# A change to a kernel

A Trainium2 kernel in raw Bass. Each change is traced through the code before it is run; then its result is given, and at the end why.

## The inputs

From the reference program:

~~~python
D_MODEL = 1024
BATCH = 1
SEQ = 1024
DEPTH = 1
DEC_BATCH = 1
DEC_SEQ = 256
PAST_LEN = 128
D_MIX = D_MODEL
HEAD_DIM = 64
D_ATTN = D_MIX // 2
N_HEADS = D_ATTN // HEAD_DIM
N_KV_HEADS = 2
Q_PER_KV = N_HEADS // N_KV_HEADS
D_KV = N_KV_HEADS * HEAD_DIM
D_CONV = D_MIX - D_ATTN
CONV_WIDTH = 31
CONV_PAD = CONV_WIDTH // 2
D_IN = D_ATTN + 2 * D_KV + 2 * D_CONV
N_EXPERTS = 16
CAPACITY_FACTOR = 2
D_EXPERT = D_MODEL
GRID_W = 64
ROPE_THETA = 10000.0
ROPE_AXIS_DIM = HEAD_DIM // 2
Q_BLOCK = 128
EPS = 1e-6
kernel_name = "hybrid_conformer_axialgqa_ec_moe_encoder"
_drawn_inputs = setup_inputs
def setup_inputs(seed: int = 0) -> dict:
    key = jax.random.key(seed)
    ks = jax.random.split(key, 24)
    f32 = jnp.float32
    nrm = lambda k, shape, sc: jax.random.normal(k, shape, f32) * sc
    D = D_MODEL
    return {
        "x_prompt": nrm(ks[0], (BATCH, SEQ, D), 1.0),
        "x_sample": nrm(ks[1], (DEC_BATCH, DEC_SEQ, D), 1.0),
        "c_prompt": nrm(ks[2], (BATCH, D), 1.0),
        "c_sample": nrm(ks[3], (DEC_BATCH, D), 1.0),
        "ada_w": nrm(ks[4], (DEPTH, D, 6 * D), 0.5 * D ** -0.5),
        "ada_b": nrm(ks[5], (DEPTH, 6 * D), 0.02),
        "norm_mix": 1.0 + nrm(ks[6], (DEPTH, D), 0.05),
        "w_in": nrm(ks[7], (DEPTH, D, D_IN), D ** -0.5),
        "q_norm": 1.0 + nrm(ks[8], (DEPTH, HEAD_DIM), 0.05),
        "k_norm": 1.0 + nrm(ks[9], (DEPTH, HEAD_DIM), 0.05),
        "conv_w": nrm(ks[10], (DEPTH, CONV_WIDTH, 1, D_CONV), CONV_WIDTH ** -0.5),
        "conv_b": nrm(ks[11], (DEPTH, D_CONV), 0.02),
        "conv_ln_g": 1.0 + nrm(ks[12], (DEPTH, D_CONV), 0.05),
        "conv_ln_b": nrm(ks[13], (DEPTH, D_CONV), 0.02),
        "w_out": nrm(ks[14], (DEPTH, D_MIX, D), D_MIX ** -0.5),
        "norm_ffn": 1.0 + nrm(ks[15], (DEPTH, D), 0.05),
        "w_router": nrm(ks[16], (DEPTH, D, N_EXPERTS), D ** -0.5),
        "w_gate": nrm(ks[17], (DEPTH, N_EXPERTS, D, D_EXPERT), D ** -0.5),
        "w_up": nrm(ks[18], (DEPTH, N_EXPERTS, D, D_EXPERT), D ** -0.5),
        "w_down": nrm(ks[19], (DEPTH, N_EXPERTS, D_EXPERT, D), D_EXPERT ** -0.5),
    }
def setup_inputs(seed=0):
    import zlib
    import numpy as np
    out = dict(_drawn_inputs(seed))
    spreads = {}
    factors = {'ada_b': 3.94,
     'norm_mix': 6.786,
     'q_norm': 8.0,
     'k_norm': 8.0,
     'conv_b': 8.0,
     'conv_ln_g': 7.046,
     'conv_ln_b': 8.0,
     'norm_ffn': 5.212}
    for name, (base, spread) in spreads.items():
        noise = np.random.default_rng([zlib.crc32(name.encode()), seed]).standard_normal(out[name].shape)
        drawn = base * np.exp(spread * noise) if base else spread * noise
        out[name] = __import__('jax').numpy.asarray(drawn.astype(out[name].dtype))
    for name, factor in factors.items():
        out[name] = (out[name] * factor).astype(out[name].dtype)
    return out
~~~

## The kernel

This version passes the check below. Parts that the changes do not touch are left out, as marked.

~~~python
from contextlib import ExitStack
import numpy as np
import concourse.bass as bass
from concourse import mybir
F32 = mybir.dt.float32
F32R = mybir.dt.float32r
U32 = mybir.dt.uint32
ACT = mybir.ActivationFunctionType
ALU = mybir.AluOpType
AX = mybir.AxisListType
P = 128
D = 1024
KC = D // P
SP_TOK, SS_TOK = 1024, 256
TOK = SP_TOK + SS_TOK
NT = TOK // P
NPAIR = NT // 2
HD = 64
NH = 8
NKV = 2
QPK = NH // NKV
DA = NH * HD
DKV = NKV * HD
DC = D - DA
CC = DC // P
TAPS = 31
PAD = TAPS // 2
D_IN = DA + 2 * DKV + 2 * DC
NQKV = DA + 2 * DKV
NE = 16
CAP_P = 2 * SP_TOK // NE
CAP_S = 2 * SS_TOK // NE
# ... lines 33 to 38 left out
A_ROW = A_LEN + 4
# ... lines 40 to 43 left out
SHIFT1, SCALE1, GATE1, SHIFT2, SCALE2, GATE2 = (i * KC for i in range(6))
ADA_BLOCK = 512
ADA_FIRST = 2 * D // ADA_BLOCK
ADA_BLOCKS = 6 * D // ADA_BLOCK
ROW_C, ROW_NMIX, ROW_NFFN, ROW_CB, ROW_LG, ROW_LB, ROW_AB = 0, 16, 24, 32, 36, 40, 44
ROWS = ROW_AB + 48
def encoder_layer(nc, x_p, x_s, c_p, c_s, ada_w, ada_b, norm_mix, w_in, q_norm, k_norm, conv_w, conv_b,
# ... lines 51 to 56 left out
    Z1 = small + 16384
# ... lines 58 to 60 left out
    def put(name, shape, dt, offset):
        return nc.alloc_sbuf_tensor_at(name, shape, dt, offset=offset)
# ... lines 63 to 68 left out
    ident = keep("ident", [P, P])
# ... lines 70 to 73 left out
    mod = keep("mod", [P, 6 * KC, 2])
    a1 = keep("a1", [P, KC, 2])
# ... lines 76 to 95 left out
    assert at["small"] + 8192 <= Z1, at["small"] + 8192 - Z1
    x_in = put("x_in", [P, 2, D], F32, Z1)
    h_t = put("h_t", [P, 2, KC, 2 * P], F32, Z1 + 8192)
    w_in_sb = put("w_in_sb", [P, KC, D_IN], F32, Z1 + 24576)
    ada = [put(f"ada{i}", [P, KC, ADA_BLOCK], F32, Z2 + 16384 * i) for i in range(3)]
    rows = put("rows", [ROWS, P], F32, Z3)
    taps_row = put("taps_row", [TAPS, DC], F32, Z3 + 512)
    gains = put("gains", [P, 2, HD], F32, Z3 + 2560)
    ngains = put("ngains", [P, 2, HD], F32, Z3 + 3072)
    cos_sb = put("cos_sb", [P, 8, HD // 2], F32, Z1 + 16384)
    sin_sb = put("sin_sb", [P, 8, HD // 2], F32, Z1 + 17408)
    q_st = put("q_st", [P, NT, NH, P], F32R, Z2)
    k_hi = put("k_hi", [P, NKV, TOK], F32R, Z2 + 40960)
    k_lo = put("k_lo", [P, NKV, TOK], F32R, Z2 + 51200)
    v_one = put("v_one", [P, NT, NKV, HD + 1], F32, Z2 + 61440)
    a_t = put("a_t", [P, CC, A_ROW], F32, Z2 + 71680)
    junk = put("junk", [P, D], F32, Z3 + 4096)
    qk = [put(f"qk{i}", [P, 10, HD], F32, Z3 + 8192 + 2560 * i) for i in range(2)]
    sq = put("sq", [P, 10, HD], F32, Z3 + 13312)
# ... lines 115 to 121 stand in the diff
    probs = put("probs", [P, 2, SP_TOK], F32, Z1 + 32768)
    probs_t = put("probs_t", [P, KC, QPK, P], F32, Z1 + 40960)
    mix_t = put("mix_t", [P, CC, TOK], F32, Z1 + 57344)
    q_now = put("q_now", [P, 2, P], F32R, Z1 + 77824)
    out_rows = put("out_rows", [P, QPK, HD], F32, Z1 + 78848)
    rsum = put("rsum", [P, QPK, 1], F32, Z1 + 79872)
    sq_c = put("sq_c", [P, CC, 512], F32, Z1 + 32768)
    rt_c = put("rt_c", [P, 512], F32, Z1 + 40960)
    rs_c = put("rs_c", [P, 512], F32, Z1 + 43008)
    x_again = put("x_again", [P, 2, D], F32, Z1 + 32768)
    x1 = put("x1", [P, 2, D], F32, Z1 + 40960)
    xn2 = put("xn2", [P, 2, D], F32, Z1 + 49152)
    h2_t = put("h2_t", [P, 2, KC, 2 * P], F32, Z2 + 65536)
    logits_t = put("logits_t", [NE, TOK], F32, Z2 + 81920)
    aff = put("aff", [P, NT, NE], F32, Z3)
# ... lines 137 to 146 left out
    down_w_sb = put("down_w_sb", [P, NS, KC, MC], F32, Z1)
    xg_p = put("xg_p", [CAP_P, D], F32, Z1 + 32768)
    xg_s = put("xg_s", [CAP_S, D], F32, Z1 + 36864)
    ye_p = put("ye_p", [CAP_P, D], F32, Z1 + 40960)
    ye_s = put("ye_s", [CAP_S, D], F32, Z1 + 45056)
    xe_t = put("xe_t", [P, KC, CAP], F32, Z1 + 49152)
    hid = put("hid", [P, KC, CAP], F32, Z1 + 54272)
    y_t = put("y_t", [P, KC, CAP], F32, Z1 + 59392)
    sil = put("sil", [P, 2, CAP], F32, Z1 + 64512)
    with ExitStack() as ctx:
        two = [ctx.enter_context(nc.psum_tensor(f"banks{2 * i}", [P, 2, 512], F32)) for i in range(4)]
        def bank(k):
            return two[k // 2][:, k % 2, :]
        def sem(name):
            return ctx.enter_context(nc.semaphore(name))
# ... lines 162 to 168 stand in the diff
        x_loaded = sem("x_loaded")
        ident_made = sem("ident_made")
        fills_made = sem("fills_made")
        cols_turned = sem("cols_turned")
        cols_ready = sem("cols_ready")
        silu_ready = sem("silu_ready")
        rows_ready = sem("rows_ready")
        rows_copied = sem("rows_copied")
        rows_turned = sem("rows_turned")
# ... lines 178 to 186 left out
        t_ready = [sem(f"t_ready{i}") for i in range(2)]
        t_free = [sem(f"t_free{i}") for i in range(2)]
        u_ready = sem("u_ready")
        sig_ready = sem("sig_ready")
        u_gated = sem("u_gated")
        qkv_ready = sem("qkv_ready")
# ... lines 193 to 201 left out
        high_ready = sem("high_ready")
# ... lines 203 to 205 left out
        conv_done = [sem(f"conv_done{c}") for c in range(CC)]
# ... lines 207 to 266 left out
        y_turned = sem("y_turned")
        ye_ready = sem("ye_ready")
        scattered = sem("scattered")
        ye_free = sem("ye_free")
        act_steps = sem("act_steps")
        pool_steps = sem("pool_steps")
        turn_at = {}
        n_turns = [0]
        def order(key, uses):
# ... lines 276 to 287 stand in the diff
        def x_rows(p):
            src = x_s[0] if group(p) else x_p[0, 2 * P * p:2 * P * (p + 1), :]
            return src.rearrange("(a q) d -> q a d", q=P)
        def a_cols(p):
            return A_SAMPLE if group(p) else A_PROMPT + 2 * P * p
        def attention_phases():
            n = 0
            for j in range(NKV):
                for t0, nt in ((0, SP_TOK // P), (SP_TOK // P, SS_TOK // P)):
# ... lines 297 to 317 left out
        def _(sp):
            for r, src, n in ((ROW_C, c_p[0], KC), (ROW_C + KC, c_s[0], KC), (ROW_NMIX, norm_mix[0], KC),
                              (ROW_NFFN, norm_ffn[0], KC), (ROW_CB, conv_b[0], CC), (ROW_LG, ln_g[0], CC),
                              (ROW_LB, ln_b[0], CC), (ROW_AB, ada_b[0], 6 * KC)):
                sp.dma_start(rows[r:r + n, :], src.rearrange("(k q) -> k q", q=P)).then_inc(rows_loaded, 16)
            sp.dma_start(taps_row[:, :], conv_w[0, :, 0, :]).then_inc(rows_loaded, 16)
            sp.dma_start(x_in[:, :, :], x_rows(0)).then_inc(x_loaded, 16)
            ada_view = ada_w[0].rearrange("(k q) (b n) -> b q k n", q=P, n=ADA_BLOCK)
            for b in range(ADA_FIRST):
                if b >= 3:
                    sp.wait_ge(rows_ready, b - 2)
                sp.dma_start(ada[b % 3][:, :, :], ada_view[b]).then_inc(ada_loaded[b % 3], 16)
                if b == 0:
                    sp.dma_start(gains[:, 0, :], q_norm[0].partition_broadcast(P)).then_inc(gains_loaded, 16)
                    sp.dma_start(gains[:, 1, :], k_norm[0].partition_broadcast(P)).then_inc(gains_loaded, 16)
                    sp.dma_start(cos_sb[:, :, :], rope_cos.rearrange("(t q) i -> q t i", q=P)).then_inc(gains_loaded, 16)
                    sp.dma_start(sin_sb[:, :, :], rope_sin.rearrange("(t q) i -> q t i", q=P)).then_inc(gains_loaded, 16)
            w_view = w_in[0].rearrange("(k q) n -> q k n", q=P)
            sp.dma_start(w_in_sb[:, :, NQKV:], w_view[:, :, NQKV:]).then_inc(wu_loaded, 16)
            sp.dma_start(w_in_sb[:, :, 0:NQKV], w_view[:, :, 0:NQKV]).then_inc(wqkv_loaded, 16)
            sp.dma_start(router[:, :, :], w_router[0].rearrange("(k q) e -> q k e", q=P)).then_inc(router_loaded, 16)
            for p in range(1, NPAIR):
# ... lines 340 to 351 stand in the diff
            down_view = w_down[0].rearrange("e (k q) (s n) -> e s q k n", q=P, n=MC)
            for p in range(NPAIR):
                if p == 0:
                    sp.wait_ge(conv_out, 3 * CC)
                    sp.wait_ge(out_copied, STEPS + 1)
                else:
                    sp.wait_ge(x1_ready, 2 * p)
                sp.dma_start(x_again[:, :, :], x_rows(p)).then_inc(x_reloaded, 16)
                if p == 0:
                    for s in range(NS):
                        sp.dma_start(gate_w_sb[:, s], gate_view[0, s]).then_inc(gate_w_loaded[s], 16)
                        sp.dma_start(up_w_sb[:, s], up_view[0, s]).then_inc(up_w_loaded[s], 16)
                for a in range(2):
                    q = 2 * p + a
                    dst_y = y_s[0] if group(p) else y_p[0, 2 * P * p:2 * P * (p + 1)]
                    dst_n = xn_s if group(p) else xn_p[2 * P * p:2 * P * (p + 1)]
                    sp.wait_ge(x1_ready, q + 1)
                    sp.dma_start(dst_y[P * a:P * (a + 1), :], x1[:, a, :]).then_inc(y_stored[a], 16)
                    sp.wait_ge(xn2_ready, q + 1)
                    sp.dma_start(dst_n[P * a:P * (a + 1), :], xn2[:, a, :]).then_inc(xn_stored[a], 16)
            sp.wait_ge(mix_ready, NT)
            for s in range(NS):
                sp.dma_start(down_w_sb[:, s], down_view[0, s]).then_inc(down_w_loaded[s], 16)
            with sp.Fori(1, NE) as e:
                for s in range(NS):
                    m = 2 * s + 1
                    sp.wait_ge(gate_ready, (e - 1) * KC + m + 1)
                    sp.dma_start(gate_w_sb[:, s], gate_view[e, s]).then_inc(gate_w_loaded[s], 16)
                    sp.wait_ge(up_ready, (e - 1) * KC + m + 1)
                    sp.dma_start(up_w_sb[:, s], up_view[e, s]).then_inc(up_w_loaded[s], 16)
                for s in range(NS):
                    m = 2 * s + 1
                    sp.wait_ge(down_ready, (e - 1) * KC + m + 1)
                    sp.dma_start(down_w_sb[:, s], down_view[e, s]).then_inc(down_w_loaded[s], 16)
        @block.gpsimd
        def _(pool):
            pool.memset(ident[:, :], 0.0).then_inc(ident_made, 1)
# ... lines 389 to 393 left out
            pool.memset(a_t[:, :, 0:A_PROMPT], 0.0).then_inc(fills_made, 1)
            pool.memset(a_t[:, :, A_PROMPT + SP_TOK:A_SAMPLE], 0.0).then_inc(fills_made, 1)
            pool.memset(a_t[:, :, A_SAMPLE + SS_TOK:A_ROW], 0.0).then_inc(fills_made, 1)
            pool.memset(v_one[:, :, :, HD:HD + 1], 1.0).then_inc(fills_made, 1)
            for q in range(NT):
# ... lines 399 to 402 left out
                pool.tensor_tensor(sq[:, :, :], qk[a][:, :, :], qk[a][:, :, :], ALU.mult).then_inc(sq_ready, 1)
# ... lines 404 to 412 left out
            for n in (n_turns[0] - 2, n_turns[0] - 1):
                pool.wait_ge(t_free[n % 2], n // 2 + 1)
            pool.wait_ge(rows_ready, ADA_BLOCKS)
            def copy_q(n, h, t, head):
                if n is not None:
                    pool.wait_ge(scores_ready, n - 1)
                pool.tensor_copy(q_now[:, h % 2, :], q_st[:, t, head, :]).then_inc(q_copied, 1)
# ... lines 420 to 434 left out
            for q in range(NT):
# ... lines 436 to 438 left out
                pool.tensor_tensor(x1[:, a, :], x1[:, a, :], x_again[:, a, :], ALU.add).then_inc(x1_ready, 1)
# ... lines 440 to 448 left out
            for a in range(2):
                pool.wait_ge(xn_stored[a], 16 * NPAIR)
                pool.wait_ge(y_stored[a], 16 * NPAIR)
            pool.sem_inc(ye_free, 1)
            fetch(0, 2)
            def expert(e, more):
# ... lines 455 to 462 left out
                pool.indirect_dma_start(y_p[0], bass.IndirectOffsetOnAxis(i_now[:, 2:3], axis=0), ye_p[:, :], None,
                                        compute_op=ALU.add).then_inc(scattered, 16)
                pool.indirect_dma_start(y_s[0], bass.IndirectOffsetOnAxis(i_now[0:CAP_S, 3:4], axis=0), ye_s[:, :], None,
                                        compute_op=ALU.add).then_inc(scattered, 16)
# ... lines 467 to 472 left out
        def _(act):
            act.wait_ge(cols_ready, 1)
            act.activation(silu_c[:, :], cols[:, ROW_C:ROW_C + 2 * KC], ACT.Silu).then_inc(silu_ready, 1)
            def copy_rows(b):
                act.wait_ge(rows_ready, b + 1)
                if b >= 2:
                    act.wait_ge(rows_turned, b - 1)
                act.activation(mod_rows[:, b % 2, :], bank(2 + b % 2)[0:2, :], ACT.Copy).then_inc(rows_copied, 1)
            for b in range(ADA_FIRST):
                copy_rows(b)
            def square_x(p):
                act.wait_ge(x_loaded, 16 * (p + 1))
                if p:
                    act.wait_ge(x_recip, p)
                for a in range(2):
                    if p or a:
                        act.wait_ge(x_squared, 2 * p + a)
# ... lines 490 to 518 stand in the diff
                    n = turn_at["q", p - 1, a] + 2
                    act.wait_ge(t_ready[n % 2], n // 2 + 1)
                act.wait_ge(qkv_ready, 2 * q + 1)
                act.activation(qk[a][:, 0:NH, :], bank(4 + a).rearrange("p (h d) -> p h d", h=NH), ACT.Copy).then_inc(qkv_copied, 1)
                act.wait_ge(qkv_ready, 2 * q + 2)
                act.activation(qk[a][:, NH:NH + NKV, :], bank(6 + a)[:, 0:DKV].rearrange("p (h d) -> p h d", h=NKV), ACT.Copy)
                act.activation(v_one[:, q, :, 0:HD], bank(6 + a)[:, DKV:2 * DKV].rearrange("p (h d) -> p h d", h=NKV),
# ... lines 526 to 553 stand in the diff
                act.activation(gate1_row[:, n // 2, 512 * (n % 2):512 * (n % 2) + 512], bank(2 + n % 2), ACT.Copy).then_inc(gate_rows_copied, 1)
            act.sem_inc(turn_bank_free, 2)
            def exponent(n, h, nk):
                act.wait_ge(max_ready, n + 1)
                act.activation(probs[:, h % 2, 0:P * nk], two[h % 2][:, :, :].rearrange("p b n -> p (b n)")[:, 0:P * nk], ACT.Exp,
                               bias=negmax[:, h:h + 1]).then_inc(probs_ready, 1)
            def probs_out(n, h, nk):
                act.wait_ge(weighed, n + 1)
                for half in range(2):
                    act.wait_ge(turned, 2 * n + half + 1)
                    kk = nk // 2
                    act.activation(probs_t[:, kk * half:kk * half + kk, h, :],
                                   bank(4 + half)[:, 0:kk * P].rearrange("p (k q) -> p k q", k=kk), ACT.Copy).then_inc(turn_bank_free, 1)
            def mix_out(step, t, j):
                act.wait_ge(out_turned, step + 1)
                act.sem_inc(act_steps, 1)
                act.activation(mix_t[:, 2 * j:2 * j + 2, bass.ds(t * P, P)], bank(7)[:, 0:2 * P].rearrange("p (c q) -> p c q", c=2),
                               ACT.Copy).then_inc(out_copied, 1)
            exponent(0, 0, phases[0][2])
            for i, (j, t0, nt, s0) in enumerate(phases):
# ... lines 574 to 586 left out
            for s, (o, n) in enumerate(((0, 512), (512, 512), (C_SAMPLE, SS_TOK))):
                for c in range(CC):
                    act.wait_ge(centred, CC * s + c + 1)
# ... lines 590 to 593 left out
                act.activation(rt_c[:, 0:n], bank(1)[:, 0:n], ACT.Sqrt, scale=1.0 / DC, bias=eps_col[:, :]).then_inc(root_ready, 1)
            for s, (o, n) in enumerate(((0, 512), (512, 512), (C_SAMPLE, SS_TOK))):
                for c in range(CC):
                    act.wait_ge(scaled, CC * s + c + 1)
                    act.activation(c_t[:, c, o:o + n], c_t[:, c, o:o + n], ACT.Silu, scale=cols[:, ROW_LG + c:ROW_LG + c + 1],
                                   bias=cols[:, ROW_LB + c:ROW_LB + c + 1]).then_inc(conv_out, 1)
            def norm2(q):
# ... lines 601 to 609 left out
                act.activation(rt_x[:, 0:1], ss_x[:, 0:1], ACT.Sqrt, scale=1.0 / D, bias=eps_col[:, :]).then_inc(x1_root, 1)
            def h2_out(p):
                for i in range(0, 4, 2):
                    n = 4 * p + i
                    act.wait_ge(t2_ready[n % 2], n // 2 + 1)
                    for c in range(2):
                        k = 2 * i + c
                        last = act.activation(h2_t[:, p % 2, k, :], bank(4 + n % 2)[:, 256 * c:256 * (c + 1)], ACT.Identity,
                                              scale=a2[:, k, group(p):group(p) + 1],
                                              bias=mod[:, SHIFT2 + k, group(p):group(p) + 1])
                    last.then_inc(t2_free[n % 2], 1)
            def logits_out(p):
                act.wait_ge(logits_ready, p + 1)
                act.activation(logits_t[:, 2 * P * p:2 * P * (p + 1)], bank(6)[0:NE, 0:2 * P], ACT.Copy).then_inc(logits_copied, 1)
# ... lines 624 to 630 left out
            def y_out(e, half):
                act.wait_ge(y_turned, 2 * e + half + 1)
                act.sem_inc(act_steps, 1)
                act.activation(ye_p[:, 512 * half:512 * half + 512], bank(6), ACT.Copy,
                               scale=g_top_p[:, bass.ds(e, 1)]).then_inc(ye_ready, 1)
                act.activation(ye_s[:, 512 * half:512 * half + 512], bank(7)[0:CAP_S, :], ACT.Copy,
                               scale=g_top_s[0:CAP_S, bass.ds(e, 1)]).then_inc(ye_ready, 1)
# ... lines 638 to 647 left out
        def _(pe):
# ... lines 649 to 651 left out
            for c in range(CC):
                last = pe.transpose(bank(0)[:, 128 + TAPS * c:128 + TAPS * (c + 1)], taps_row[:, P * c:P * (c + 1)],
                                    ident[0:TAPS, 0:TAPS])
            last.then_inc(cols_turned, 1)
            silu_pair = silu_c[:, :].rearrange("p (g k) -> p k g", g=2)
            def mod_block(b, w, loads):
                if b == 0:
                    pe.wait_ge(silu_ready, 1)
                if b >= 2:
                    pe.wait_ge(rows_copied, b - 1)
                pe.wait_ge(ada_loaded[loads[0]], 16 * loads[1])
                for k in range(KC):
                    last = pe.matmul(bank(2 + b % 2)[0:2, :], silu_pair[:, k, :], w[:, k, :], start=(k == 0), stop=(k == KC - 1))
                last.then_inc(rows_ready, 1)
            def mod_turn(b):
                pe.wait_ge(rows_copied, b + 1)
                for j in range(4):
                    last = pe.transpose(bank(7)[:, 2 * (4 * b + j):2 * (4 * b + j) + 2], mod_rows[:, b % 2, P * j:P * (j + 1)],
                                        ident[0:2, 0:2])
                last.then_inc(rows_turned, 1)
            for b in range(ADA_FIRST):
                mod_block(b, ada[b % 3], (b % 3, b // 3 + 1))
# ... lines 674 to 711 stand in the diff
                if q >= 2:
# ... lines 713 to 745 stand in the diff
                pe.wait_ge(diag_ready, 4 * n + 4)
                if n >= 2:
                    pe.wait_ge(gate_rows_copied, n - 1)
                for i in range(4):
                    last = pe.matmul(bank(2 + n % 2)[:, P * i:P * (i + 1)], ones[:, :], diag[:, n % 2, i, :], start=True, stop=True)
                last.then_inc(gate_rows_ready, 1)
            pe.wait_ge(gate_rows_copied, 4)
            last_turn = n_turns[0] - 1
            for n in (last_turn - 1, last_turn):
                pe.wait_ge(t_free[n % 2], n // 2 + 1)
            def scores(n, h, j, t0, nk, first=False):
# ... lines 757 to 760 left out
                for c in range(0, P * nk, 512):
                    w = min(512, P * nk - c)
                    for part, ks in enumerate((k_hi, k_lo)):
                        last = pe.matmul(two[h % 2][:, c // 512, 0:w], q_now[:, h % 2, :], ks[:, j, k0 + c:k0 + c + w],
                                         start=(part == 0), stop=(part == 1))
# ... lines 766 to 820 left out
            for s, (o, n) in enumerate(((0, 512), (512, 512), (C_SAMPLE, SS_TOK))):
                if s:
                    pe.wait_ge(centred, CC * s)
# ... lines 824 to 946 left out
        def _(dve):
            dve.wait_ge(cols_turned, 1)
            dve.tensor_copy(cols[:, :], bank(0)[:, 0:ROWS]).then_inc(cols_ready, 1)
            dve.tensor_copy(taps[:, :, :], bank(0)[:, 128:128 + CC * TAPS].rearrange("p (c t) -> p c t", c=CC)).then_inc(cols_ready, 1)
            dve.wait_ge(gains_loaded, 64)
            dve.tensor_scalar(gains[:, 0, :], gains[:, 0, :], HD ** -0.5, None, ALU.mult).then_inc(gains_scaled, 1)
            dve.wait_ge(gains_scaled, 1)
            dve.tensor_scalar(ngains[:, :, :], gains[:, :, :], -1.0, None, ALU.mult).then_inc(gains_scaled, 1)
            dve.wait_ge(gains_scaled, 2)
            for g in range(2):
# ... lines 957 to 962 left out
                for b in range(2):
                    dve.tensor_tensor(out_c[:, :, :, b], cos_sb[:, :, :], over_tiles(gain[:, :, b]), ALU.mult).then_inc(tables_ready, 1)
                dve.tensor_tensor(out_s[:, :, :, 0], sin_sb[:, :, :], over_tiles(ngain[:, :, 1]), ALU.mult).then_inc(tables_ready, 1)
                dve.tensor_tensor(out_s[:, :, :, 1], sin_sb[:, :, :], over_tiles(gain[:, :, 0]), ALU.mult).then_inc(tables_ready, 1)
            def norm_x(p):
# ... lines 968 to 970 left out
                for a in range(2):
                    dve.tensor_scalar(x_in[:, a, :], x_in[:, a, :], rs_x[:, a:a + 1], None, ALU.mult).then_inc(x_normed, 1)
            norm_x(0)
            dve.wait_ge(rows_turned, ADA_FIRST)
            dve.wait_ge(cols_ready, 2)
            def mod_cols(c0, c1):
                bias = cols[:, ROW_AB + c0:ROW_AB + c1].unsqueeze(2).to_broadcast([P, c1 - c0, 2])
                dve.tensor_tensor(mod[:, c0:c1, :], bank(7)[:, 2 * c0:2 * c1].rearrange("p (c g) -> p c g", g=2), bias,
                                  ALU.add).then_inc(mod_ready, 1)
            mod_cols(0, GATE1)
            dve.wait_ge(mod_ready, 1)
            def scale_of(out, norm_row, scale_col):
                gain = cols[:, norm_row:norm_row + KC].unsqueeze(2).to_broadcast([P, KC, 2])
                dve.scalar_tensor_tensor(out=out[:, :, :], in0=mod[:, scale_col:scale_col + KC, :], scalar=1.0, in1=gain,
# ... lines 985 to 1015 stand in the diff
                dve.tensor_reduce(ss_q[:, a, :], sq[:, :, :], AX.X, ALU.add).then_inc(sq_summed, 1)
                dve.wait_ge(q_root, q + 1)
                dve.reciprocal(rs_q[:, a, :], rt_q[:, a, :]).then_inc(q_recip, 1)
                dve.wait_ge(q_recip, q + 1)
                dve.tensor_tensor(qk[a][:, :, :], qk[a][:, :, :], rs_q[:, a, :].unsqueeze(2).to_broadcast([P, 10, HD]),
                                  ALU.mult).then_inc(q_normed, 1)
                dve.wait_ge(q_normed, q + 1)
                for g, h0, nh in ((0, 0, NH), (1, NH, NKV)):
                    tab = rope_c[:, q % 8, g:g + 1, :].to_broadcast([P, nh, HD])
                    dve.tensor_tensor(rot1[:, h0:h0 + nh, :], qk[a][:, h0:h0 + nh, :], tab, ALU.mult).then_inc(rot1_ready, 1)
# ... lines 1026 to 1048 stand in the diff
                dve.wait_ge(conv_done[c], n)
                dve.scalar_tensor_tensor(out=c_t[:, c, :], in0=a_t[:, c, bass.ds(k, C_LEN)], scalar=taps[:, c, bass.ds(k, 1)],
                                         in1=c_t[:, c, :], op0=ALU.mult, op1=ALU.add).then_inc(conv_done[c], 1)
            dve.wait_ge(rotated, NT)
            n = n_turns[0] - 1
            dve.wait_ge(t_ready[n % 2], n // 2 + 1)
            for c in range(CC):
                dve.tensor_scalar(c_t[:, c, :], conv_slices(c, 0), taps[:, c, 0:1], cols[:, ROW_CB + c:ROW_CB + c + 1],
                                  ALU.mult, ALU.add).then_inc(conv_done[c], 1)
            for k in range(1, TAPS_FIRST):
                for c in range(CC):
                    tap(c, k, k)
            dve.wait_ge(rows_turned, ADA_BLOCKS)
# ... lines 1062 to 1064 left out
            for n in range(4):
                if n >= 2:
                    dve.wait_ge(gate_rows_ready, n - 1)
                for i in range(4):
                    k = GATE1 + 4 * (n % 2) + i
                    dve.tensor_scalar(diag[:, n % 2, i, :], ident[:, :], mod[:, k, n // 2:n // 2 + 1], None, ALU.mult).then_inc(diag_ready, 1)
# ... lines 1071 to 1074 left out
            def divide(step):
                dve.wait_ge(weighed, step * QPK + 2 * QPK)
                o = bank(6)[:, 0:QPK * (HD + 1)].rearrange("q (h d) -> q h d", h=QPK)
                dve.reciprocal(rsum[:, :, :], o[:, :, HD:HD + 1]).then_inc(sums_inverted, 1)
                dve.wait_ge(sums_inverted, step + 1)
                dve.tensor_tensor(out_rows[:, :, :], o[:, :, 0:HD], rsum[:, :, :].to_broadcast([P, QPK, HD]), ALU.mult).then_inc(out_divided, 1)
# ... lines 1081 to 1104 left out
            for s, (o, n) in enumerate(((0, 512), (512, 512), (C_SAMPLE, SS_TOK))):
                dve.wait_ge(mean_ready, s + 1)
                for c in range(CC):
                    dve.scalar_tensor_tensor(out=c_t[:, c, o:o + n], in0=bank(0)[:, 0:n], scalar=-1.0 / DC, in1=c_t[:, c, o:o + n],
                                             op0=ALU.mult, op1=ALU.add).then_inc(centred, 1)
# ... lines 1110 to 1112 left out
                dve.wait_ge(squared, CC * (s + 1))
                for c in range(CC):
                    dve.tensor_tensor(c_t[:, c, o:o + n], c_t[:, c, o:o + n], rs_c[:, 0:n], ALU.mult).then_inc(scaled, 1)
            def gate_mix(q):
# ... lines 1117 to 1122 left out
                dve.tensor_tensor(x1[:, a, :], two[a][:, :, :].rearrange("p b n -> p (b n)"), gate1_row[:, g, :], ALU.mult).then_inc(mix_gated, 1)
# ... lines 1124 to 1215 left out
def rope_tables():
# ... lines 1217 to 1219 left out
    col = (pos % 64).astype(np.float32)
# ... lines 1221 to 1239 left out
~~~

## The check

Each version is built for the chip and then run in the instruction-level simulator with its race detector on. The run must end, and the outputs must be finite and agree with the reference within bounds. A version can fail by a data race, a semaphore race, a deadlock, NaN or inf, wrong values, a read of memory that it has not written, or a refusal by the build. The simulator fills memory that was never written with NaN and refuses most reads of bytes that still belong to an earlier tile. The race detector takes semaphore waits and drains, with what follows from them, as order. Queue order serves between TensorE's matmuls and transposes, except in the row-tile case below; on another engine it does not order a compute instruction's write after an earlier compute instruction's read, whatever the distance. It also counts as data races, when nothing orders them, two engines on one PSUM bank and 32-partition quadrant, reads included; two matmuls from different row tiles of one tiling mode into one bank and quadrant; and two Pool instructions in which different Q7 cores both read or both write the same 16 partitions, the cores being counted from each operand's start partition. A wait on an engine's compute instruction covers its earlier compute instructions. Most reads of SBUF or PSUM bytes last written under another tensor's name are refused, padding included.

## Change 1, to the kernel above

~~~diff
--- before.py
+++ after.py
@@ -115,7 +115,7 @@
     rot1 = sq
     rot2 = put("rot2", [P, 10, HD], F32, Z3 + 15872)
     sig = put("sig", [P, 2, 2 * P], F32, Z3 + 18432)
-    ada2 = [put(f"ada2_{i}", [P, KC, ADA_BLOCK], F32, Z1 + 32768 + 16384 * i) for i in range(3)]
+    ada2 = [put(f"ada2_{i}", [P, KC, ADA_BLOCK], F32, o) for i, o in enumerate((Z1, Z1 + 32768, Z1 + 49152, Z1 + 65536))]
     diag = put("diag", [P, 2, 4, P], F32, Z1 + 32768)
     c_t = put("c_t", [P, CC, C_LEN], F32, Z3)
     w_out_sb = put("w_out_sb", [P, KC, D], F32, Z1)
@@ -162,7 +162,7 @@
         rows_loaded = sem("rows_loaded")
         gains_loaded = sem("gains_loaded")
         router_loaded = sem("router_loaded")
-        ada_loaded = [sem(f"ada_loaded{i}") for i in range(3)]
+        ada_loaded = [sem(f"ada_loaded{i}") for i in range(4)]
         wu_loaded = sem("wu_loaded")
         wqkv_loaded = sem("wqkv_loaded")
         w_out_loaded = sem("w_out_loaded")
@@ -276,12 +276,13 @@
             turn_at[key] = n_turns[0]
             n_turns[0] += uses
         order(("x", 0), 4)
-        for p in range(NPAIR):
-            if p:
-                order(("q", p - 1, 1), 3)
-            if p + 1 < NPAIR:
-                order(("x", p + 1), 4)
-            order(("q", p, 0), 3)
+        for p in range(1, NPAIR + 1):
+            if p > 1:
+                order(("q", p - 2, 0), 3)
+                order(("q", p - 2, 1), 3)
+            if p < NPAIR:
+                order(("x", p), 4)
+        order(("q", NPAIR - 1, 0), 3)
         order(("q", NPAIR - 1, 1), 3)
         def group(p):
             return 1 if p == NPAIR - 1 else 0
@@ -340,12 +341,17 @@
                 n = turn_at["x", p - 1] + 3
                 sp.wait_ge(t_ready[n % 2], n // 2 + 1)
                 sp.dma_start(x_in[:, :, :], x_rows(p)).then_inc(x_loaded, 16)
-            sp.wait_ge(qkv_ready, 2 * NT)
+            n = turn_at["x", NPAIR - 1] + 3
+            sp.wait_ge(t_ready[n % 2], n // 2 + 1)
+            sp.wait_ge(qkv_ready, 2 * NT - 4)
             for b in range(ADA_FIRST, ADA_BLOCKS):
                 i = b - ADA_FIRST
-                if i >= 3:
-                    sp.wait_ge(rows_ready, b - 2)
-                sp.dma_start(ada2[i % 3][:, :, :], ada_view[b]).then_inc(ada_loaded[i % 3], 16)
+                if i == 1:
+                    sp.wait_ge(qkv_ready, 2 * NT)
+                if i >= 4:
+                    sp.wait_ge(rows_ready, b - 3)
+                sp.dma_start(ada2[i % 4][:, :, :], ada_view[b]).then_inc(ada_loaded[i % 4], 16)
+            sp.wait_ge(rows_ready, ADA_FIRST + 5)
             sp.dma_start(w_out_sb[:, :, :], w_out[0].rearrange("(k q) n -> q k n", q=P)).then_inc(w_out_loaded, 16)
             gate_view = w_gate[0].rearrange("e (k q) (s n) -> e s q k n", q=P, n=MC)
             up_view = w_up[0].rearrange("e (k q) (s n) -> e s q k n", q=P, n=MC)
@@ -490,29 +496,27 @@
                     act.activation(junk[:, :], x_in[:, a, :], ACT.Square, accum_out=ss_x[:, a:a + 1]).then_inc(x_squared, 1)
                 act.wait_ge(x_squared, 2 * p + 2)
                 act.activation(rt_x[:, :], ss_x[:, :], ACT.Sqrt, scale=1.0 / D, bias=eps_col[:, :]).then_inc(x_root, 1)
-            def x_out(p):
-                for i in range(0, 4, 2):
-                    n = turn_at["x", p] + i
-                    act.wait_ge(t_ready[n % 2], n // 2 + 1)
-                    for c in range(2):
-                        k = 2 * i + c
-                        last = act.activation(h_t[:, p % 2, k, :], bank(n % 2)[:, 256 * c:256 * (c + 1)], ACT.Identity,
-                                              scale=a1[:, k, group(p):group(p) + 1],
-                                              bias=mod[:, SHIFT1 + k, group(p):group(p) + 1])
-                    last.then_inc(t_free[n % 2], 1)
-            def high_out(p, a):
+            def x_out(p, i):
+                n = turn_at["x", p] + i
+                act.wait_ge(t_ready[n % 2], n // 2 + 1)
+                for c in range(2):
+                    k = 2 * i + c
+                    last = act.activation(h_t[:, (p + 1) % 2, k, :], bank(n % 2)[:, 256 * c:256 * (c + 1)], ACT.Identity,
+                                          scale=a1[:, k, group(p):group(p) + 1],
+                                          bias=mod[:, SHIFT1 + k, group(p):group(p) + 1])
+                last.then_inc(t_free[n % 2], 1)
+            def high_out(p, a, i):
                 t = 2 * p + a
-                for i in range(3):
-                    n = turn_at["q", p, a] + i
-                    act.wait_ge(t_ready[n % 2], n // 2 + 1)
-                    if i < 2:
-                        src = bank(n % 2)[0:HD, :].rearrange("d (h q) -> d h q", h=4)
-                        last = act.activation(q_st[0:HD, t, 4 * i:4 * i + 4, :], src, ACT.Copy)
-                    else:
-                        src = bank(n % 2)[0:HD, 0:NKV * P].rearrange("d (j q) -> d j q", j=NKV)
-                        act.activation(k_hi[0:HD, :, P * t:P * (t + 1)], src, ACT.Copy)
-                        last = act.activation(k_hi[HD:P, :, P * t:P * (t + 1)], src, ACT.Copy)
-                    last.then_inc(high_ready, 1)
+                n = turn_at["q", p, a] + i
+                act.wait_ge(t_ready[n % 2], n // 2 + 1)
+                if i < 2:
+                    src = bank(n % 2)[0:HD, :].rearrange("d (h q) -> d h q", h=4)
+                    last = act.activation(q_st[0:HD, t, 4 * i:4 * i + 4, :], src, ACT.Copy)
+                else:
+                    src = bank(n % 2)[0:HD, 0:NKV * P].rearrange("d (j q) -> d j q", j=NKV)
+                    act.activation(k_hi[0:HD, :, P * t:P * (t + 1)], src, ACT.Copy)
+                    last = act.activation(k_hi[HD:P, :, P * t:P * (t + 1)], src, ACT.Copy)
+                last.then_inc(high_ready, 1)
             def copies(p, a):
                 q = 2 * p + a
                 if q >= 2:
@@ -526,28 +530,43 @@
                                ACT.Copy).then_inc(qkv_copied, 1)
                 act.wait_ge(sq_summed, q + 1)
                 act.activation(rt_q[:, a, :], ss_q[:, a, :], ACT.Sqrt, scale=1.0 / HD, bias=eps_col[:, :]).then_inc(q_root, 1)
+            def sigmoid(p, i):
+                n = CC * p + i
+                act.wait_ge(u_ready, n + 1)
+                if n >= 2:
+                    act.wait_ge(u_gated, n - 1)
+                act.activation(sig[:, n % 2, :], bank(2 + n % 2)[:, 256:512], ACT.Sigmoid).then_inc(sig_ready, 1)
             act.wait_ge(fills_made, 6)
             square_x(0)
             act.wait_ge(scale_ready, 1)
-            x_out(0)
+            x_out(0, 0)
+            x_out(0, 2)
             for p in range(NPAIR):
                 if p + 1 < NPAIR:
                     square_x(p + 1)
-                for i in range(CC):
-                    n = CC * p + i
-                    act.wait_ge(u_ready, n + 1)
-                    if n >= 2:
-                        act.wait_ge(u_gated, n - 1)
-                    act.activation(sig[:, n % 2, :], bank(2 + n % 2)[:, 256:512], ACT.Sigmoid).then_inc(sig_ready, 1)
-                if p:
-                    high_out(p - 1, 1)
+                sigmoid(p, 0)
+                if p:
+                    for i in range(3):
+                        high_out(p - 1, 0, i)
+                sigmoid(p, 1)
+                if p:
+                    high_out(p - 1, 1, 0)
+                    high_out(p - 1, 1, 1)
+                sigmoid(p, 2)
+                if p:
+                    high_out(p - 1, 1, 2)
+                if p + 1 < NPAIR:
+                    x_out(p + 1, 0)
+                sigmoid(p, 3)
+                if p + 1 < NPAIR:
+                    x_out(p + 1, 2)
                 copies(p, 0)
-                if p + 1 < NPAIR:
-                    x_out(p + 1)
                 copies(p, 1)
-                high_out(p, 0)
-            high_out(NPAIR - 1, 1)
-            for b in range(ADA_FIRST, ADA_BLOCKS):
+            copy_rows(ADA_FIRST)
+            for a in range(2):
+                for i in range(3):
+                    high_out(NPAIR - 1, a, i)
+            for b in range(ADA_FIRST + 1, ADA_BLOCKS):
                 copy_rows(b)
             for n in range(4):
                 act.wait_ge(gate_rows_ready, n + 1)
@@ -674,38 +693,36 @@
                 if b:
                     mod_turn(b - 1)
             mod_turn(ADA_FIRST - 1)
-            def turn_x(p):
+            def turn_x(p, i):
+                n = turn_at["x", p] + i
                 pe.wait_ge(x_normed, 2 * p + 2)
-                for i in range(4):
-                    n = turn_at["x", p] + i
-                    if n >= 2:
-                        pe.wait_ge(t_free[n % 2], n // 2)
-                    for c in range(2):
-                        for a in range(2):
-                            last = pe.transpose(bank(n % 2)[:, 256 * c + P * a:256 * c + P * (a + 1)],
-                                                x_in[:, a, P * (2 * i + c):P * (2 * i + c + 1)], ident[:, :])
-                    last.then_inc(t_ready[n % 2], 1)
-            def turn_q(p, a):
+                if n >= 2:
+                    pe.wait_ge(t_free[n % 2], n // 2)
+                for c in range(2):
+                    for a in range(2):
+                        last = pe.transpose(bank(n % 2)[:, 256 * c + P * a:256 * c + P * (a + 1)],
+                                            x_in[:, a, P * (2 * i + c):P * (2 * i + c + 1)], ident[:, :])
+                last.then_inc(t_ready[n % 2], 1)
+            def turn_q(p, a, i):
+                n = turn_at["q", p, a] + i
                 pe.wait_ge(rotated, 2 * p + a + 1)
-                for i in range(3):
-                    n = turn_at["q", p, a] + i
-                    pe.wait_ge(t_free[n % 2], n // 2)
-                    for h in range(4 if i < 2 else NKV):
-                        last = pe.transpose(bank(n % 2)[0:HD, P * h:P * (h + 1)], qk[a][:, 4 * i + h, :], ident[:, :])
-                    last.then_inc(t_ready[n % 2], 1)
-            def project_u(p):
-                for b in range(2):
-                    n = turn_at["x", p] + 2 + b
-                    pe.wait_ge(t_free[n % 2], n // 2 + 1)
-                for i in range(CC):
-                    n = CC * p + i
-                    if n >= 2:
-                        pe.wait_ge(u_gated, n - 1)
-                    for part in range(2):
-                        col = NQKV + DC * part + P * i
-                        for k in range(KC):
-                            last = pe.matmul(bank(2 + n % 2)[:, 256 * part:256 * part + 256], w_in_sb[:, k, col:col + P],
-                                             h_t[:, p % 2, k, :], start=(k == 0), stop=(k == KC - 1))
+                pe.wait_ge(t_free[n % 2], n // 2)
+                for h in range(4 if i < 2 else NKV):
+                    last = pe.transpose(bank(n % 2)[0:HD, P * h:P * (h + 1)], qk[a][:, 4 * i + h, :], ident[:, :])
+                last.then_inc(t_ready[n % 2], 1)
+            def project_u(p, i, part):
+                if i == 0 and part == 0:
+                    for b in range(2):
+                        n = turn_at["x", p] + 2 + b
+                        pe.wait_ge(t_free[n % 2], n // 2 + 1)
+                n = CC * p + i
+                if n >= 2:
+                    pe.wait_ge(u_gated, n - 1)
+                col = NQKV + DC * part + P * i
+                for k in range(KC):
+                    last = pe.matmul(bank(2 + n % 2)[:, 256 * part:256 * part + 256], w_in_sb[:, k, col:col + P],
+                                     h_t[:, (p + 1) % 2, k, :], start=(k == 0), stop=(k == KC - 1))
+                if part == 1:
                     last.then_inc(u_ready, 1)
             def project_qkv(p, a):
                 q = 2 * p + a
@@ -713,33 +730,56 @@
                     pe.wait_ge(qkv_copied, 2 * q - 2)
                 for b, c0, n in ((4 + a, 0, DA), (6 + a, DA, 2 * DKV)):
                     for k in range(KC):
-                        last = pe.matmul(bank(b)[:, 0:n], h_t[:, p % 2, k, P * a:P * (a + 1)], w_in_sb[:, k, c0:c0 + n],
+                        last = pe.matmul(bank(b)[:, 0:n], h_t[:, (p + 1) % 2, k, P * a:P * (a + 1)], w_in_sb[:, k, c0:c0 + n],
                                          start=(k == 0), stop=(k == KC - 1))
                     last.then_inc(qkv_ready, 1)
-            turn_x(0)
+            for i in range(4):
+                turn_x(0, i)
             pe.wait_ge(wu_loaded, 16)
             pe.wait_ge(rows_copied, ADA_FIRST)
             for p in range(NPAIR):
-                project_u(p)
-                if p:
-                    turn_q(p - 1, 1)
+                project_u(p, 0, 0)
+                project_u(p, 0, 1)
+                if p:
+                    turn_q(p - 1, 0, 0)
+                    turn_q(p - 1, 0, 1)
+                project_u(p, 1, 0)
+                if p:
+                    turn_q(p - 1, 0, 2)
+                project_u(p, 1, 1)
+                project_u(p, 2, 0)
+                if p:
+                    turn_q(p - 1, 1, 0)
+                    turn_q(p - 1, 1, 1)
+                project_u(p, 2, 1)
+                if p:
+                    turn_q(p - 1, 1, 2)
+                project_u(p, 3, 0)
+                if p + 1 < NPAIR:
+                    turn_x(p + 1, 0)
+                    turn_x(p + 1, 1)
+                project_u(p, 3, 1)
+                if p + 1 < NPAIR:
+                    turn_x(p + 1, 2)
+                    turn_x(p + 1, 3)
                 if p == 0:
                     pe.wait_ge(wqkv_loaded, 16)
                     pe.wait_ge(mod_ready, 1)
                 project_qkv(p, 0)
-                if p + 1 < NPAIR:
-                    turn_x(p + 1)
                 project_qkv(p, 1)
-                turn_q(p, 0)
-            turn_q(NPAIR - 1, 1)
+            def mod_block2(b):
+                i = b - ADA_FIRST
+                prior = 1 + (ADA_FIRST - 1 - i % 4) // 3 if i % 4 < 3 else 0
+                mod_block(b, ada2[i % 4], (i % 4, prior + i // 4 + 1))
             pe.wait_ge(u_gated, CC * NPAIR)
+            mod_block2(ADA_FIRST)
+            for a in range(2):
+                for i in range(3):
+                    turn_q(NPAIR - 1, a, i)
             pe.wait_ge(qkv_copied, 2 * NT)
-            for b in range(ADA_FIRST, ADA_BLOCKS):
-                i = b - ADA_FIRST
-                prior = 2 if i % 3 == 0 else 1
-                mod_block(b, ada2[i % 3], (i % 3, prior + i // 3 + 1))
-                if i:
-                    mod_turn(b - 1)
+            for b in range(ADA_FIRST + 1, ADA_BLOCKS):
+                mod_block2(b)
+                mod_turn(b - 1)
             mod_turn(ADA_BLOCKS - 1)
             pe.wait_ge(rows_copied, ADA_BLOCKS)
             for n in range(4):
@@ -985,31 +1025,29 @@
                                          op0=ALU.add, op1=ALU.mult).then_inc(scale_ready, 1)
             scale_of(a1, ROW_NMIX, SCALE1)
             dve.wait_ge(scale_ready, 1)
-            def x_out(p):
+            def x_out(p, i):
                 g = group(p)
-                for i in range(1, 4, 2):
-                    n = turn_at["x", p] + i
-                    dve.wait_ge(t_ready[n % 2], n // 2 + 1)
-                    for c in range(2):
-                        k = 2 * i + c
-                        last = dve.tensor_scalar(h_t[:, p % 2, k, :], bank(n % 2)[:, 256 * c:256 * (c + 1)], a1[:, k, g:g + 1],
-                                                 mod[:, SHIFT1 + k, g:g + 1], ALU.mult, ALU.add)
-                    last.then_inc(t_free[n % 2], 1)
-            def low_out(p, a):
+                n = turn_at["x", p] + i
+                dve.wait_ge(t_ready[n % 2], n // 2 + 1)
+                for c in range(2):
+                    k = 2 * i + c
+                    last = dve.tensor_scalar(h_t[:, (p + 1) % 2, k, :], bank(n % 2)[:, 256 * c:256 * (c + 1)], a1[:, k, g:g + 1],
+                                             mod[:, SHIFT1 + k, g:g + 1], ALU.mult, ALU.add)
+                last.then_inc(t_free[n % 2], 1)
+            def low_out(p, a, i):
                 t = 2 * p + a
-                for i in range(3):
-                    n = turn_at["q", p, a] + i
-                    dve.wait_ge(high_ready, 3 * t + i + 1)
-                    if i < 2:
-                        src = bank(n % 2)[0:HD, :].rearrange("d (h q) -> d h q", h=4)
-                        last = dve.tensor_tensor(q_st[HD:P, t, 4 * i:4 * i + 4, :], src,
-                                                 q_st[0:HD, t, 4 * i:4 * i + 4, :].bitcast(F32), ALU.subtract)
-                    else:
-                        src = bank(n % 2)[0:HD, 0:NKV * P].rearrange("d (j q) -> d j q", j=NKV)
-                        for lo in (0, HD):
-                            last = dve.tensor_tensor(k_lo[lo:lo + HD, :, P * t:P * (t + 1)], src,
-                                                     k_hi[0:HD, :, P * t:P * (t + 1)].bitcast(F32), ALU.subtract)
-                    last.then_inc(t_free[n % 2], 1)
+                n = turn_at["q", p, a] + i
+                dve.wait_ge(high_ready, 3 * t + i + 1)
+                if i < 2:
+                    src = bank(n % 2)[0:HD, :].rearrange("d (h q) -> d h q", h=4)
+                    last = dve.tensor_tensor(q_st[HD:P, t, 4 * i:4 * i + 4, :], src,
+                                             q_st[0:HD, t, 4 * i:4 * i + 4, :].bitcast(F32), ALU.subtract)
+                else:
+                    src = bank(n % 2)[0:HD, 0:NKV * P].rearrange("d (j q) -> d j q", j=NKV)
+                    for lo in (0, HD):
+                        last = dve.tensor_tensor(k_lo[lo:lo + HD, :, P * t:P * (t + 1)], src,
+                                                 k_hi[0:HD, :, P * t:P * (t + 1)].bitcast(F32), ALU.subtract)
+                last.then_inc(t_free[n % 2], 1)
             def qk_norm(q):
                 a = q % 2
                 dve.wait_ge(sq_ready, q + 1)
@@ -1026,23 +1064,37 @@
                 dve.wait_ge(rot1_ready, 2 * q + 2)
                 dve.wait_ge(rot2_ready, q + 1)
                 dve.tensor_tensor(qk[a][:, :, :], rot1[:, :, :], rot2[:, :, :], ALU.add).then_inc(rotated, 1)
-            x_out(0)
+            def gate_u(p, i):
+                n = CC * p + i
+                dve.wait_ge(sig_ready, n + 1)
+                dve.tensor_tensor(a_t[:, i, a_cols(p):a_cols(p) + 2 * P], bank(2 + n % 2)[:, 0:256], sig[:, n % 2, :],
+                                  ALU.mult).then_inc(u_gated, 1)
+            x_out(0, 1)
+            x_out(0, 3)
             for p in range(NPAIR):
                 if p + 1 < NPAIR:
                     norm_x(p + 1)
-                for i in range(CC):
-                    n = CC * p + i
-                    dve.wait_ge(sig_ready, n + 1)
-                    dve.tensor_tensor(a_t[:, i, a_cols(p):a_cols(p) + 2 * P], bank(2 + n % 2)[:, 0:256], sig[:, n % 2, :],
-                                      ALU.mult).then_inc(u_gated, 1)
-                if p:
-                    low_out(p - 1, 1)
+                gate_u(p, 0)
+                if p:
+                    for i in range(3):
+                        low_out(p - 1, 0, i)
+                gate_u(p, 1)
+                if p:
+                    low_out(p - 1, 1, 0)
+                    low_out(p - 1, 1, 1)
+                gate_u(p, 2)
+                if p:
+                    low_out(p - 1, 1, 2)
+                if p + 1 < NPAIR:
+                    x_out(p + 1, 1)
+                gate_u(p, 3)
+                if p + 1 < NPAIR:
+                    x_out(p + 1, 3)
                 qk_norm(2 * p)
-                if p + 1 < NPAIR:
-                    x_out(p + 1)
                 qk_norm(2 * p + 1)
-                low_out(p, 0)
-            low_out(NPAIR - 1, 1)
+            for a in range(2):
+                for i in range(3):
+                    low_out(NPAIR - 1, a, i)
             dve.wait_ge(u_gated, CC * NPAIR)
             dve.wait_ge(fills_made, 6)
             def tap(c, k, n):
~~~

### Trace

**Step 1. Hunks in order.**
- `ada2`: four 16384-byte tensors at Z1, Z1+32768, Z1+49152, Z1+65536 instead of three.
- `ada_loaded`: four semaphores.
- `order`: turn numbers move both q tiles of a pair into the next pair, before the next x.
- SP: new waits before and inside the second ada loop, and a wait before the `w_out_sb` load.
- ACT: `x_out` and `high_out` split by i; `h_t` slot becomes `(p + 1) % 2`; new `sigmoid`; `copy_rows(ADA_FIRST)` moved before the last `high_out` calls.
- PE: turns and projections split and interleaved; `mod_block2` introduced, its first block before the last turns.
- DVE: `x_out`, `low_out`, `gate_u` split and interleaved.

**Step 2. Turn numbers.** By hand: x0 is 0–3; x1 4–7; q(0,0) 8–10; q(0,1) 11–13; x2 14–17; q(1,·) 18–23; x3 24–27; q(2,·) 28–33; x4 34–37; q(3,·) 38–43; q(4,·) 44–49. PE issues x1 at p=0, then q(p-1,0), q(p-1,1), x(p+1), and after the loop the last six: the same order. Every x start is even, so i=0 and 2 use bank 0 (ACT) and i=1 and 3 bank 1 (DVE). `t_free[n % 2]` gets one increment per turn; PE waits `t_free[n % 2], n // 2` before turn n, so the ACT and DVE increments of one semaphore come one at a time and cannot stand in for each other.

**Step 3. Slot swap: does pair 0 overwrite the rope tables?** `h_t` begins at Z1+8192, 8192 bytes a slot, so slot 1 begins at Z1+16384, where `cos_sb` (1024 bytes) and `sin_sb` (1024 bytes) lie. Pair 0 now writes slot 1. Chunk k takes 256·4 = 1024 bytes, so k=0 covers cos and k=1 covers sin. Both are written by ACT's `x_out(0, 0)`, behind `act.wait_ge(scale_ready, 1)`. DVE increments that in `scale_of(a1, ...)`, after its cos and sin reads in the table loop; the wait covers earlier DVE instructions. DVE's own writes are k=2, 3, 6, 7, off the tables. The tables were loaded before `dve.wait_ge(gains_loaded, 64)`. All eight chunks are written before `project_u(0, ...)`, which waits for turns 2 and 3 to be freed, so no byte is read under the old name.

**Step 4. Slot reuse.** Pairs 0, 2, 4 take slot 1 and pairs 1, 3 slot 0; PE reads with the same `(p + 1) % 2`. `x_out(2, 0)` writes slot 1 after `t_ready` of turn 14, which PE issues after `project_qkv(0, 1)`. The readers of pair 0 are therefore covered.

**Step 5. A middle trip, p=1: can the four engines lock?**
- PE does u(1,0), giving `u_ready` 5, then turns 8 and 9, needing `t_free` 4 and 4: x1 freed at p=0. u(1,1,0) needs `u_gated` 4.
- Turn 10 needs `t_free[0]` 5, from `low_out(0,0,0)`, after `gate_u(1,0)` and `high_ready` 1. ACT reaches that after `sigmoid(1,0)`. Satisfied.
- u(1,1,1), then u(1,2,0), which needs `u_gated` 5. Turns 11 and 12 need turns 9 and 10 freed, and both are freed by `low_out(0,0,·)` before `gate_u(1,1)`.
- Turn 13 needs turn 11 freed, by `low_out(0,1,0)` after `gate_u(1,1)`; u(1,1,1) was already issued.
- u(1,3,0) needs `u_gated` 6. Turn 14 needs turn 12, turn 15 needs turn 13: `low_out(0,1,2)` follows `gate_u(1,2)`, whose u(1,2,1) is issued.
- u(1,3,1) follows. Turns 16 and 17 need `x_out(2,0)` and `x_out(2,1)`, placed before `sigmoid(1,3)` and `gate_u(1,3)`.

No wait points forward. At p=0 turns 4 and 5 need `x_normed` 4 from `norm_x(1)`, the first DVE work, whose x load waits only for turn 3.

**Step 6. `qk` reuse.** `high_out(p,0)` is now a pair later. `copies(p,a)` still waits for `t_ready` of `turn_at["q", p - 1, a] + 2`. PE issues those turns before `project_qkv(p, 0)`, so qk is read before being overwritten and the wait is reachable. `high_ready` still rises in order of t, matching `3 * t + i + 1`. The Pool lines between square and rotation are left out; their counts are per q, and q order is unchanged.

**Step 7. PSUM.** Splitting u into parts puts turns between two finished accumulation groups; the Trainium skill says a first matmul clears bits over its own bank only, and the turns go to banks 0 and 1. `project_u` waits `u_gated, n - 1` before writing bank 2 + n%2. `mod_block2(4)` writes bank 2 after `u_gated` 20, by which time both readers are done. `mod_turn(4)` writes bank 7 only after `qkv_copied, 2 * NT`.

**Step 8. The ada2[0] load.** It covers Z1 to Z1+16384: `x_in` and slot 0. SP waits for turn 37 (`t_ready[1]` 19), the last reader of `x_in`; ACT's squares and DVE's scaling precede it through `x_normed`. Slot 0 belongs last to pair 3, finished at `qkv_ready` 16 = 2·10−4. Pair 4 uses slot 1. The other three lie in `w_in_sb` (Z1+24576 to Z1+81920); `if i == 1` waits for all 20 projections. ada2[3] ends at Z1+81920, as the old ada2[2] did.

**Step 9. Load counts.** First phase: slot 0 twice, slots 1 and 2 once. `prior` gives 1+3//3=2, 1, 1, and 0 for slot 3. So i=0 waits 48, i=3 waits 16, i=4 waits 64, i=7 waits 32: all right. Reuse at b=8 waits `rows_ready` 5, meaning block 4 read; b=11 waits 8, block 7 read. No two loads of one semaphore are in flight together.

**Step 10. `w_out_sb`, Z1 to Z1+32768.** Its overlap is ada2[0], last read at block 8, plus slot 1 and the start of w_in. `ADA_FIRST + 5` = 9 means block 8 has completed, along with PE's earlier reads. `diag` at Z1+32768 waits for `rows_turned` 12; `q_now` for `rows_ready` 12.

**Step 11. The tail.** PE: block 4, turns 44–49, blocks 5 to 11. ACT: both copies, `copy_rows(4)` (needs `rows_ready` 5), `high_out`, then `copy_rows(5)`. DVE: both `qk_norm`, then `low_out`. Block 4 needs only `u_gated` 20, `rows_copied` 3 and the load from Step 8, none of them dependent on the last turns. `copy_rows(4)` needs `rows_turned` 3, reached in the first phase. Block 6 needs `rows_copied` 5, already given. `c_t` over qk and sig waits for `rotated` 10 and turn 49, the last PE reading of qk.

**Step 12. Weighing.** No access was found unordered and no wait unreachable. The riskiest new access is pair 0's write over `cos_sb`, closed by `act.wait_ge(scale_ready, 1)`; next is the early ada2[0] load, closed by the turn 37 wait and `qkv_ready, 2 * NT - 4`. What remains is the unseen Pool and allocation lines. The forecast is a pass.

Verdict before the run: it passes the check (chance of passing: 91 in 100).

### Result

The version passed the check.

## Why change 1 passed

A near version failed with a data race:

~~~text
RaceCondition: Single-core race (core 0)
WRITE(w_out_sb_105) without proper synchronization with prior op READ(ada2_0_99) which is PE instruction #758, but this WRITE is only synchronized with PE instructions through #753. The current op is SDMA packets on HWDGE queue of SP (qSPDynamicHW) engines 0,1,2,3,4,5,6,7,8,9,10,11,12,13,14,15 (#33 on engine 0).
Prior Instruction I-2607 :  PE Matmult wait:S[ada_loaded0]>=64 out=[dt.float32@banks2_set:[[1024, 2], [1, 512]]] in=[dt.float32@ada2_0_99_set:[[4096, 128], [1, 512]], dt.float32@silu_c_53_set:[[16, 128], [8, 2]]] start_tensor_calc=True stop_tensor_calc=False tile_size=(128, 32) tile_position=(0, 0) 
[cut]
~~~

From that version to this one:

~~~diff
--- before.py
+++ after.py
@@ -352,4 +352,5 @@
                     sp.wait_ge(rows_ready, b - 3)
                 sp.dma_start(ada2[i % 4][:, :, :], ada_view[b]).then_inc(ada_loaded[i % 4], 16)
+            sp.wait_ge(rows_ready, ADA_FIRST + 5)
             sp.dma_start(w_out_sb[:, :, :], w_out[0].rearrange("(k q) n -> q k n", q=P)).then_inc(w_out_loaded, 16)
             gate_view = w_gate[0].rearrange("e (k q) (s n) -> e s q k n", q=P, n=MC)
~~~

The tightest place is the `w_out_sb` load. It fills Z1 to Z1+32768, and the change put `ada2[0]` at Z1 to Z1+16384. That buffer serves block 4 and, reloaded, block 8. The last ada load is b = 11, which waits `rows_ready` 11 - 3 = 8, so SP then knows only that blocks 0 to 7 are read. `sp.wait_ge(rows_ready, ADA_FIRST + 5)` is 9, the increment on block 8's last matmul.

The near version lacks that line. Its message names a write of `w_out_sb_105` against a PE read of `ada2_0_99` that waits `S[ada_loaded0]>=64`. That is block 8: prior 2 + 4//4 + 1 = 4 loads of 16. It is #758, with order only through #753. That fits block 7's last matmul, the four transposes of `mod_turn(6)`, then block 8's first matmul (a count from the code).

The deciding rule is from the message: a DMA write must be ordered after an earlier engine's read of the same bytes. The code gives no order but the semaphore. The kernel before the change loaded `w_out_sb` without this wait, protected by layout: its `ada2` began at Z1+32768, where `w_out_sb` ends, and `qkv_ready, 2 * NT` covered the older tensors.

On a chip. No chip run of this version is shown, and a pass in the simulator leaves that open.

The trace in hindsight. The forecast was right. Step 10 decided it: it found that `w_out_sb` overlaps `ada2[0]`, "last read at block 8", and that 9 on `rows_ready` means block 8 has completed. Steps 8 and 9 supplied the layout and the load counts, and the message's 64 agrees with theirs for i=4.

Step 12 ranked the write over `cos_sb` and the early `ada2[0]` load as riskiest; both are closed by the lines it names, while the near run broke at the access of Step 10. The result settles the doubts over the rope tables, the turn order and the tail. Step 6 relied on left-out Pool lines, and said so.

To carry over. When a rotating buffer moves under a tensor loaded after the loop, compute which block the loop's last wait covers. The buffer's own last reader can be a later block, and then the load needs its own wait.
